# A change to a kernel

A Trainium2 kernel in Tile. Each change is traced through the code before it is run; then its result is given, and at the end why.

## The inputs

From the reference program:

~~~python
D_MODEL = 1024
BATCH = 1
SEQ = 512
DEPTH = 1
DEC_BATCH = 1
DEC_SEQ = 1024
PAST_LEN = 128
D_RNN = D_MODEL
N_LRU_HEADS = 8
LRU_BLOCK = D_RNN // N_LRU_HEADS
LRU_C = 8.0
CONV_A_WIDTH = 4
CONV_A_LEFT = 2
D_FNET = D_MODEL // 2
N_FNET_GROUPS = 4
FNET_GROUP = D_FNET // N_FNET_GROUPS
D_FF = 2816
CONV_F_WIDTH = 3
CONV_F_LEFT = 1
N_MOD = 6
RMS_EPS = 1e-6
D_IN = 2 * D_RNN + D_FNET + 2 * D_MODEL
kernel_name = "hybrid_rglru_fnet_convffn_encoder"
_drawn_inputs = setup_inputs
def setup_inputs(seed: int = 0) -> dict:
    key = jax.random.key(seed)
    ks = jax.random.split(key, 32)
    f32 = jnp.float32
    nrm = lambda k, shape, scale: jax.random.normal(k, shape, f32) * scale
    p = jax.random.uniform(ks[13], (DEPTH, 2, D_RNN), f32, 0.9, 0.999)
    return {
        'x_prompt': nrm(ks[0], (BATCH, SEQ, D_MODEL), 1.0),
        'x_sample': nrm(ks[1], (DEC_BATCH, DEC_SEQ, D_MODEL), 1.0),
        'c_prompt': nrm(ks[2], (BATCH, D_MODEL), 1.0),
        'c_sample': nrm(ks[3], (DEC_BATCH, D_MODEL), 1.0),
        'w_ada': nrm(ks[4], (DEPTH, D_MODEL, N_MOD * D_MODEL), D_MODEL ** -0.5),
        'b_ada': nrm(ks[5], (DEPTH, N_MOD * D_MODEL), 0.02),
        'g_pre_mix': 1.0 + nrm(ks[6], (DEPTH, D_MODEL), 0.02),
        'w_in': nrm(ks[7], (DEPTH, D_MODEL, D_IN), D_MODEL ** -0.5),
        'conv_w': nrm(ks[8], (DEPTH, CONV_A_WIDTH, D_RNN), CONV_A_WIDTH ** -0.5),
        'conv_b': nrm(ks[9], (DEPTH, D_RNN), 0.02),
        'w_lru_a': nrm(ks[10], (DEPTH, 2, N_LRU_HEADS, LRU_BLOCK, LRU_BLOCK), LRU_BLOCK ** -0.5),
        'b_lru_a': nrm(ks[11], (DEPTH, 2, D_RNN), 0.02),
        'w_lru_x': nrm(ks[12], (DEPTH, 2, N_LRU_HEADS, LRU_BLOCK, LRU_BLOCK), LRU_BLOCK ** -0.5),
        'b_lru_x': nrm(ks[14], (DEPTH, 2, D_RNN), 0.02),
        'lru_lambda': jnp.log(p) - jnp.log1p(-p),
        'w_a_out': nrm(ks[15], (DEPTH, D_RNN, D_MODEL), D_RNN ** -0.5),
        'w_b_out': nrm(ks[16], (DEPTH, D_FNET, D_MODEL), D_FNET ** -0.5),
        'w_o': nrm(ks[17], (DEPTH, D_MODEL, D_MODEL), D_MODEL ** -0.5),
        'g_post_mix': 1.0 + nrm(ks[18], (DEPTH, D_MODEL), 0.02),
        'g_pre_ffn': 1.0 + nrm(ks[19], (DEPTH, D_MODEL), 0.02),
        'w_up': nrm(ks[20], (DEPTH, D_MODEL, 2 * D_FF), D_MODEL ** -0.5),
        'ffn_conv_w': nrm(ks[21], (DEPTH, CONV_F_WIDTH, 2 * D_FF), CONV_F_WIDTH ** -0.5),
        'ffn_conv_b': nrm(ks[22], (DEPTH, 2 * D_FF), 0.02),
        'w_down': nrm(ks[23], (DEPTH, D_FF, D_MODEL), D_FF ** -0.5),
        'g_post_ffn': 1.0 + nrm(ks[24], (DEPTH, D_MODEL), 0.02),
    }
def setup_inputs(seed=0):
    import zlib
    import numpy as np
    out = dict(_drawn_inputs(seed))
    spreads = {}
    factors = {'g_pre_mix': 4.285,
     'conv_b': 2.863,
     'b_lru_a': 8.0,
     'b_lru_x': 8.0,
     'g_post_mix': 5.209,
     'g_pre_ffn': 13.772,
     'ffn_conv_b': 16.051,
     'g_post_ffn': 20.907}
    for name, (base, spread) in spreads.items():
        noise = np.random.default_rng([zlib.crc32(name.encode()), seed]).standard_normal(out[name].shape)
        drawn = base * np.exp(spread * noise) if base else spread * noise
        out[name] = __import__('jax').numpy.asarray(drawn.astype(out[name].dtype))
    for name, factor in factors.items():
        out[name] = (out[name] * factor).astype(out[name].dtype)
    return out
~~~

## The kernel

This version passes the check below. Parts that the changes do not touch are left out, as marked.

~~~python
import math
from contextlib import ExitStack
import numpy as np
import concourse.bass as bass
import concourse.tile as tile
from concourse import mybir
from concourse._compat import with_exitstack
F32 = mybir.dt.float32
F32R = mybir.dt.float32r
AF = mybir.ActivationFunctionType
ALU = mybir.AluOpType
PSUM = bass.MemoryType.PSUM
DRAM = bass.MemoryType.DRAM
D = 1024
KT = D // 128
HEADS = 8
DFF = 2816
FT = DFF // 128
GRP = 4
NPQ = 516
HALF = 258
WIDE = 1032
EPS = 1e-6
BIG_BUFS = 40
RAW_BUFS = 3
HL_BUFS = 4
AHEAD = 3
LOAD_AHEAD = 5
V_CONVW = 0
V_CONVB = 32
V_BLRU = 40
V_LAM = 72
V_GPM = 88
V_GOM = 96
V_GPF = 104
V_GOF = 112
V_BADA = 120
V_FW = 168
V_FB = 300
V_C = 344
V_END = 360
class Seq:
    def __init__(self, name, idx, n, x, y):
        self.name, self.idx, self.n, self.x, self.y = name, idx, n, x, y
        self.nf = 1024 // n
        self.tt = n // 128
        self.chunks = n // 512
        self.groups = KT // self.nf
        self.mirror = n == 1024
        self.pq_tiles = self.tt // 2 if self.mirror else self.tt
class Unit:
    def __init__(self, src, cols, mix=False, on_act=False, whole=True):
        self.src, self.cols, self.mix, self.on_act, self.whole = src, cols, mix, on_act, whole
        self.raw = self.hi = self.lo = None
class Step:
    def __init__(self, mm=None, post=None, unit=None, pre=None, loads=()):
        self.mm, self.post, self.unit, self.pre, self.loads = mm, post, unit, pre, loads
class Enc:
    def __init__(self, ctx, tc, a, outs):
        self.tc, self.nc, self.a = tc, tc.nc, a
        self.const = ctx.enter_context(tc.tile_pool(name="const", bufs=1))
        self.sb = ctx.enter_context(tc.tile_pool(name="sb", bufs=1))
        self.psp = ctx.enter_context(tc.tile_pool(name="psp", bufs=4, space=PSUM))
        self.dr = ctx.enter_context(tc.tile_pool(name="dr", bufs=1, space=DRAM))
        self.uid = 0
        self.late = []
        self.grow = {}
        self.cvec = {}
        self.now = 0
        self.p = Seq("p", 0, 512, a["x_prompt"], outs[0])
        self.s = Seq("s", 1, 1024, a["x_sample"], outs[1])
    def nm(self, s):
        self.uid += 1
        return f"{s}{self.uid}"
    def big(self, shape, dtype=F32, name="b"):
        return self.sb.tile(shape, dtype, tag="big", bufs=BIG_BUFS, name=self.nm(name))
    def small(self, cols=1):
        return self.sb.tile([128, cols], F32, tag="small", bufs=32, name=self.nm("sm"))
    def ps(self, shape):
        return self.psp.tile(shape, F32, tag="ps", bufs=4, name=self.nm("ps"))
    def dram(self, shape, name):
        return self.dr.tile(shape, F32, tag=name, name=name)
    def split(self, hi, lo, src, act=False, keep=None):
        nc = self.nc
        if act:
            nc.scalar.activation(out=hi, in_=src, func=AF.Copy)
        else:
            nc.vector.tensor_copy(hi, src)
        nc.vector.tensor_tensor(out=lo, in0=src[:, 0:keep], in1=hi[:, 0:keep].bitcast(F32), op=ALU.subtract)
    def split_all(self, pairs):
        nc = self.nc
        for out, src in pairs:
            nc.scalar.activation(out=out[:, 0, :], in_=src, func=AF.Copy)
        for out, src in pairs:
            nc.vector.tensor_tensor(out=out[:, 1, :], in0=src, in1=out[:, 0, :].bitcast(F32), op=ALU.subtract)
    def load_unit(self, u):
        u.raw = self.sb.tile([128, u.cols], F32, tag="raw", bufs=RAW_BUFS, name=self.nm("raw"))
        self.nc.sync.dma_start(out=u.raw, in_=u.src)
    def prep_unit(self, u):
        hl = self.sb.tile([128, 2, u.cols], F32R, tag="hl", bufs=HL_BUFS, name=self.nm("hl"))
        u.hi, u.lo = hl[:, 0, :], hl[:, 1, :]
        src = u.raw
        if u.mix:
            nc = self.nc
            src = self.big([128, u.cols], name="wb")
            ab = u.raw[:, 0:512].rearrange("p (s c) -> p s c", s=2)
            nc.vector.tensor_tensor(out=src[:, 0:256], in0=ab[:, 0, :], in1=ab[:, 1, :], op=ALU.add)
            nc.vector.tensor_tensor(out=src[:, 256:512], in0=ab[:, 1, :], in1=ab[:, 0, :], op=ALU.subtract)
            nc.vector.tensor_copy(src[:, 512:640], u.raw[:, 512:640])
        if u.mix:
            self.split(u.hi, u.lo[:, 0:512], src, keep=512)
            nc.vector.tensor_tensor(
                out=u.hi[64:96, 512:640], in0=src[64:96, 512:640], in1=u.hi[64:96, 512:640].bitcast(F32), op=ALU.subtract)
            return
        self.split(u.hi, u.lo, src, act=u.on_act)
    def defer(self, fn, d):
        self.late.append((self.now + d, fn))
    def begin(self, steps):
        self.steps = steps
        self.units = [s for s in steps if s.unit is not None or s.pre is not None]
        self.ld = self.pp = self.rl = 0
    def load_to(self, k):
        while self.ld < min(len(self.units), k):
            if self.units[self.ld].unit is not None:
                self.load_unit(self.units[self.ld].unit)
            self.ld += 1
    def prep_to(self, k):
        while self.pp < min(len(self.units), k):
            self.load_to(self.pp + 1)
            u = self.units[self.pp]
            if u.pre is not None:
                u.pre()
            if u.unit is not None and u.unit.whole:
                self.prep_unit(u.unit)
            self.pp += 1
            self.load_to(self.pp + RAW_BUFS)
    def emit(self):
        pos = 0
        for i, s in enumerate(self.steps):
            while self.rl < min(len(self.steps), i + LOAD_AHEAD + 1):
                for f in self.steps[self.rl].loads:
                    f()
                self.rl += 1
            self.load_to(self.pp + RAW_BUFS)
            self.prep_to(pos + AHEAD + 1)
            if s.unit is not None or s.pre is not None:
                pos += 1
            if s.mm is not None:
                s.mm()
            if s.post is not None:
                s.post()
            due = [f for t, f in self.late if t <= self.now]
            self.late = [(t, f) for t, f in self.late if t > self.now]
            for f in due:
                f()
            self.now += 1
    def flush(self):
        while self.late:
            due = [f for t, f in self.late if t <= self.now]
            self.late = [(t, f) for t, f in self.late if t > self.now]
            for f in due:
                f()
            self.now += 1
    def mmul(self, *args, **kw):
        self.nc.tensor.matmul(*args, **kw)
    def trans(self, *args):
        self.nc.tensor.transpose(*args)
    def passes(self, u, xh, xl):
        return ((u.hi, xh), (u.hi, xl), (u.lo, xh))
    def fm_mm(self, outs, u, col0, xh, xl, first=True, last=True):
        nk = len(xh)
        for k in range(nk):
            for q, (w, x) in enumerate(self.passes(u, xh, xl)):
                for out, cols in outs:
                    self.mmul(
                        out, lhsT=w[:, col0 + k * 128:col0 + (k + 1) * 128], rhs=x[k][:, cols],
                        start=(first and k == 0 and q == 0), stop=(last and k == nk - 1 and q == 2))
    def km_mm(self, outs, lhs, u, nk, ncol, first, last):
        for j in range(nk):
            for o, out in enumerate(outs):
                lh, ll = lhs(j, o)
                w = slice(j * ncol, (j + 1) * ncol)
                for q, (l, r) in enumerate(((lh, u.hi), (lh, u.lo), (ll, u.hi))):
                    self.mmul(
                        out, lhsT=l, rhs=r[:, w],
                        start=(first and j == 0 and q == 0), stop=(last and j == nk - 1 and q == 2))
    def fm_chunks(self, sq, ps, f, mirror=False):
        n = sq.n
        cols = [slice(0, 512), slice(n, n // 2, -1) if mirror else slice(512, 1024)]
        return [(ps[:, f, c * 512:(c + 1) * 512], cols[c]) for c in range(sq.chunks)]
    def fm_steps(self, sq, table, tiles, xh, xl, post, on_act=False, mirror=False):
        box = {}
        steps = []
        for f, m in enumerate(tiles):
            u = Unit(table[m], KT * 128, on_act=on_act)
            def mm(u=u, f=f):
                if f == 0:
                    box["ps"] = self.ps([128, sq.nf, sq.n])
                self.fm_mm(self.fm_chunks(sq, box["ps"], f, mirror), u, 0, xh(), xl())
            steps.append(Step(mm=mm, unit=u))
        steps[-1].post = lambda: post(box.pop("ps"))
        return steps
    def setup(self):
        nc, a = self.nc, self.a
        self.wxb = self.dram([KT, 128, NPQ], "wxb")
        self.ident = self.const.tile([128, 128], F32, name="ident")
        self.fold = self.const.tile([128, 130], F32, name="fold")
        self.vec = self.const.tile([128, V_END], F32, name="vec")
        self.ones = self.const.tile([128, 128], F32, name="ones")
        self.odd = self.const.tile([1, HALF], F32R, name="odd")
        self.mhalf = self.const.tile([128, 1], F32, name="mhalf")
        self.halfb = self.const.tile([128, 32], F32, name="halfb")
        self.k2 = self.const.tile([128, 16], F32, name="k2")
        self.nk4 = self.const.tile([128, 16], F32, name="nk4")
        self.mod = self.const.tile([128, 6, 2, 8], F32, name="mod")
        self.gs = self.const.tile([128, 2, 2, 8], F32, name="gs")
        self.gtg = self.const.tile([128, 2, 2, 8], F32, name="gtg")
        self.cact = self.const.tile([128, 8, 16, 2], F32, name="cact")
        nc.sync.dma_start(out=self.vec, in_=a["vec"])
        nc.sync.dma_start(out=self.ident, in_=a["ident"])
    def setup_vec(self):
# ... lines 222 to 230 left out
        sc = self.small(16)
        nc.scalar.activation(out=th, in_=c, func=AF.Tanh, scale=0.5)
        nc.vector.scalar_tensor_tensor(out=sc, in0=th, scalar=1.0, in1=c, op0=ALU.add, op1=ALU.mult)
        src = sc.rearrange("p (k o s) -> p k o s", o=1, s=2).to_broadcast([128, 8, 16, 2])
# ... lines 235 to 239 left out
        nc.scalar.activation(out=ab, in_=lam, func=AF.Abs)
        nc.scalar.activation(out=e, in_=ab, func=AF.Exp, scale=-1.0)
        nc.vector.tensor_scalar(out=den, in0=e, scalar1=2.0, scalar2=None, op0=ALU.add)
        nc.vector.reciprocal(out=den, in_=den)
# ... lines 244 to 254 left out
    def cond_step(self):
        nc = self.nc
        raw = []
        def ld():
            for s in range(2):
                raw.append(self.big([128, 1024], name="c"))
                nc.sync.dma_start(out=raw[s], in_=self.a["c"][s:s + 1, :].to_broadcast([128, 1024]))
        def post():
            for s in range(2):
                t = self.cvec[s] = self.big([128, 1024], name="cs")
                nc.scalar.activation(out=t, in_=raw[s], func=AF.Tanh, scale=0.5)
                nc.vector.scalar_tensor_tensor(out=t, in0=t, scalar=1.0, in1=raw[s], op0=ALU.add, op1=ALU.mult)
            raw.clear()
        return Step(loads=[ld], post=post)
    def ada_steps(self, job):
        nc = self.nc
        box = {}
        def ld(k):
            def f():
                box[k] = self.big([128, 1024], name="ada")
                nc.sync.dma_start(out=box[k], in_=self.a["w_adaT"][job - 2, k])
            return f
        def dot(k, s):
            def f():
                w = box.pop(k) if s else box[k]
                out = w if s else self.big([128, 1024], name="adap")
                nc.vector.scalar_tensor_tensor(
                    out=out, in0=w, scalar=0.5, in1=self.cvec[s], op0=ALU.mult, op1=ALU.mult,
                    accum_out=self.mod[:, job, s, k:k + 1])
            return f
# ... lines 285 to 304 left out
    def gate_rows(self, sub):
        nc = self.nc
        ps = self.ps([16, 128])
        self.trans(ps, self.gtg[:, sub].rearrange("p s k -> p (s k)"), self.ident)
        sb = self.sb.tile([16, 128], F32, tag="gaterow", bufs=1, name=self.nm("gr"))
        nc.vector.tensor_copy(sb, ps)
        self.grow[sub] = self.dram([16, 128], f"grow{sub}")
        self.defer(lambda: nc.sync.dma_start(out=self.grow[sub], in_=sb), 1)
    def gate_steps(self, sq, sub, box):
        def ld():
            box["gate"] = self.big([128, 1024], name="gate")
            src = self.grow[sub].rearrange("(s k) c -> s (k c)", s=2)[sq.idx:sq.idx + 1, :]
            self.nc.sync.dma_start(out=box["gate"], in_=src.to_broadcast([128, 1024]))
        return [Step(post=ld)]
    def fold_loads(self):
        nc = self.nc
        nc.sync.dma_start(out=self.fold, in_=self.a["fold"])
        tiles = []
        for g in range(4):
            tiles.append(self.big([128, 1024], name="wxbt"))
            nc.sync.dma_start(out=tiles[g], in_=self.a["wxbT"][g])
        return tiles
    def fold_in(self, tiles, out, ks):
        nc = self.nc
        for k in ks:
# ... lines 330 to 336 left out
            nc.scalar.activation(
                out=w[:, 0:256].rearrange("p (h g c) -> p h g c", h=2, g=2), in_=v[:, :, :, 0:64], func=AF.Copy)
            nc.scalar.activation(
                out=w[:, 260:516].rearrange("p (h g c) -> p h g c", h=2, g=2), in_=v[:, :, :, 64:128], func=AF.Copy)
            nc.vector.tensor_copy(
                w[:, 256:260].rearrange("p (h g c) -> p h g c", h=2, g=2), v[:, :, :, 128:129])
            out.append(w)
    def norm_rows(self, x, later):
# ... lines 345 to 349 left out
        self.rstd(rs, ss)
        def scale():
            if later:
                nc.scalar.activation(out=xn, in_=x, func=AF.Copy, scale=rs[:, 0:1])
            else:
                nc.vector.tensor_scalar(out=xn, in0=x, scalar1=rs[:, 0:1], scalar2=None, op0=ALU.mult)
        if later:
            self.defer(scale, 1)
        else:
            scale()
        return xn
    def rstd(self, rs, ss):
        nc = self.nc
        ms = self.small()
        nc.gpsimd.tensor_scalar(out=ms, in0=ss, scalar1=1.0 / D, scalar2=EPS, op0=ALU.mult, op1=ALU.add)
        nc.gpsimd.tensor_tensor(out=rs, in0=ms, in1=self.mhalf, op=ALU.pow)
    def h_steps(self, sq, src, sub, box, quads=False):
        nc = self.nc
# ... lines 368 to 370 left out
        def ld(t):
            def f():
                x = self.big([128, 1024], name="x")
                nc.sync.dma_start(out=x, in_=src[t * 128:(t + 1) * 128, :])
                rows.append(x)
            return f
        def norm(t):
            return lambda: xn.append(self.norm_rows(rows[t], True))
        def tr(g):
            def f():
# ... lines 381 to 386 left out
                n = sq.n
                mirror = sq.mirror and sub == 0
                w = n + 2 if mirror else n
                h = self.big([128, sq.nf, w], name="h")
                parts = [(slice(0, 512), slice(0, 512)), (slice(513, 1025), slice(1023, 511, -1))]
                for i in range(sq.nf):
                    k = g * sq.nf + i
                    for o, src in parts if mirror else [(slice(0, n), slice(0, n))]:
                        nc.scalar.activation(
                            out=h[:, i, o], in_=ps[:, i, src], func=AF.Identity,
                            scale=self.gs[:, sub, sq.idx, k:k + 1], bias=self.mod[:, 3 * sub, sq.idx, k:k + 1])
                if mirror:
                    nc.vector.tensor_copy(h[:, 0, 512:513], h[:, 0, 1024:1025])
# ... lines 400 to 403 left out
                hi = self.big([128, sq.nf, n + 2 if mirror else n], F32R, name="hh")
                lo = self.big([128, sq.nf, n + 2 if mirror else n], F32R, name="hl")
                self.split(hi[:, :, 0:w], lo[:, :, 0:w], h[:, :, 0:w])
                for i in range(sq.nf):
                    box["hi"].append(hi[:, i, :])
                    box["lo"].append(lo[:, i, :])
            def blocks(h):
                for c in range(2):
                    t = self.big([128, 2, 512], F32R, name="hx")
                    self.split(t[:, 0, :], t[:, 1, :], h[:, 0, c * 512:(c + 1) * 512])
                    box.setdefault((g // 4, c), []).append(t)
            return f
# ... lines 416 to 418 left out
    def lead_in(self, sq, src, jobs, hb, sizes):
        nc, a = self.nc, self.a
        hb["hi"], hb["lo"] = [], []
        x, xn, ada, w, ps, tr, sb = [], [], {}, {}, {}, {}, {}
        parts = [(sum(sizes[:i]), nk) for i, nk in enumerate(sizes)]
        def load(q):
# ... lines 425 to 427 left out
            for i in range(nk):
                ks = slice(i * KT // nk, (i + 1) * KT // nk)
                for v in (1, 0):
                    t = self.big([128, KT // nk, nk * 128], name="ada")
                    nc.sync.dma_start(out=t, in_=a["w_ada"][v, ks, :, cols].rearrange("k p c -> p k c"))
                    ada[q].append(t)
            for j, (nm, g, _) in enumerate(jobs):
                t = w[q, j] = self.big([128, sq.nf, nk * 128], name="lw")
                nc.sync.dma_start(
                    out=t, in_=a[nm][g * sq.nf:(g + 1) * sq.nf, :, cols].rearrange("m p c -> p m c"))
        def split_w(q, j, wait=False):
            cols = sq.nf * parts[q][1] * 128
            u = Unit(None, cols)
            u.hi = self.big([128, cols], F32R, name="lwh")
            u.lo = self.big([128, cols], F32R, name="lwl")
            raw = w[q, j].rearrange("p m c -> p (m c)")
            w[q, j] = u
            nc.vector.tensor_copy(u.hi, raw)
            low = lambda: nc.vector.tensor_tensor(out=u.lo, in0=raw, in1=u.hi.bitcast(F32), op=ALU.subtract)
            if wait:
                return low
            low()
        def ada_mm(q):
# ... lines 451 to 464 left out
            sb[q] = self.sb.tile([32 * ng, n], F32, tag="adasb", bufs=1, name=self.nm("adasb"))
            nc.vector.tensor_copy(sb[q], acc)
        def ada_out(q):
            k0, nk = parts[q]
            ng = 2 if nk % 2 else 4
            nb = 2 * nk // ng
            t = self.ps([128, nb, ng, 32])
            rows = sb.pop(q)
            for b in range(nb):
                self.trans(t[:, b].rearrange("p j r -> p (j r)"), rows[:, b * 128:(b + 1) * 128],
# ... lines 475 to 487 left out
        def turn(q, i):
            k0, nk = parts[q]
            nk = min(2, nk - i)
            tr[q, i] = self.ps([128, nk, 512])
            for f in range(nk):
                k = k0 + i + f
                for t in range(4):
                    self.trans(tr[q, i][:, f, t * 128:(t + 1) * 128], xn[t][:, k * 128:(k + 1) * 128], self.ident)
        def modulate(q, i, then=None):
# ... lines 497 to 499 left out
            hi = self.big([128, nk, 512], F32R, name="hh")
            lo = self.big([128, nk, 512], F32R, name="hl")
            t = tr.pop((q, i))
            for f in range(nk):
                k = k0 + i + f
                nc.scalar.activation(
                    out=h[:, f, :], in_=t[:, f, :], func=AF.Identity,
                    scale=self.gs[:, 0, sq.idx, k:k + 1], bias=self.mod[:, 0, sq.idx, k:k + 1])
            for f in range(nk):
                self.split(hi[:, f, :], lo[:, f, :], h[:, f, :])
                hb["hi"].append(hi[:, f, :])
                hb["lo"].append(lo[:, f, :])
                if f == 0 and then is not None:
                    then()
        taps = self.fold_loads()
# ... lines 515 to 533 left out
        for q, (k0, nk) in enumerate(parts):
            for i in range(6):
                j, f = divmod(i, 2)
                if q == 0 and f == 0:
                    ps[j] = self.ps([128, 2, 512])
                ks = slice(k0, k0 + nk)
                self.fm_mm([(ps[j][:, f, :], slice(0, 512))], w[q, j], f * nk * 128, hb["hi"][ks], hb["lo"][ks],
                           first=q == 0, last=q == last)
                if q == last:
# ... lines 543 to 545 left out
                    continue
                if i == 1 and q < last - 1:
                    load(q + 2)
                    if q == last - 2:
# ... lines 550 to 557 left out
                if i == 2:
                    ada_out(q + 1)
                if i in (3, 4) and 2 * (i - 3) < parts[q + 1][1]:
                    turn(q + 1, 2 * (i - 3))
                    modulate(q + 1, 2 * (i - 3))
    def conv_a(self, sq, ps, g, box):
# ... lines 564 to 566 left out
        for f in range(sq.nf):
            m = g * sq.nf + f
            w = self.vec[:, V_CONVW + 4 * m:V_CONVW + 4 * m + 4]
            nc.scalar.activation(
                out=xc[:, f, :], in_=ps[:, f, :], func=AF.Identity, scale=w[:, 2:3],
                bias=self.vec[:, V_CONVB + m:V_CONVB + m + 1])
        for tap, o in ((0, slice(2, n)), (1, slice(1, n)), (3, slice(0, n - 1))):
# ... lines 574 to 580 left out
        hi = self.big([128, sq.nf, n], F32R, name="xch")
        lo = self.big([128, sq.nf, n], F32R, name="xcl")
        self.split(hi, lo, xc)
        box[g] = (xc, hi, lo)
    def lru_step(self, sq, g, box, hs):
        nc = self.nc
        n, nf = sq.n, sq.nf
        cols = nf * 512
        u = Unit(self.a["w_lru_" + sq.name][g], cols)
        th = {}
        def mm():
            xc, hi, lo = box[g]
            for d in range(2):
                for ty in range(2):
# ... lines 595 to 599 left out
                    for f in range(nf):
                        b = (d * 2 + ty) * 8 + g * nf + f
                        nc.scalar.activation(out=t[:, f, :], in_=ps[:, f, :], func=AF.Tanh, scale=0.5,
                                             bias=self.halfb[:, b:b + 1])
                    th[d, ty] = t
            for d in range(2):
                r = th[d, 0]
                ea = self.big([128, nf, n], name="ea")
                for f in range(nf):
                    k = d * 8 + g * nf + f
                    nc.scalar.activation(out=ea[:, f, :], in_=r[:, f, :], func=AF.Exp,
                                         scale=self.nk4[:, k:k + 1], bias=self.nk4[:, k:k + 1])
                    nc.scalar.activation(out=r[:, f, :], in_=r[:, f, :], func=AF.Tanh,
                                         scale=self.k2[:, k:k + 1], bias=self.k2[:, k:k + 1])
                nc.scalar.activation(out=r, in_=r, func=AF.Relu)
                th[d, 2], th[d, 3] = ea, r
        def s1():
            xc = box[g][0]
            for d in range(2):
                i = th[d, 1]
                nc.vector.scalar_tensor_tensor(out=i, in0=i, scalar=1.0, in1=xc, op0=ALU.add, op1=ALU.mult)
            for d in range(2):
                i = th[d, 1]
                nc.vector.scalar_tensor_tensor(out=i, in0=th[d, 2], scalar=1.0, in1=i, op0=ALU.add, op1=ALU.mult)
        def s2():
            for d in range(2):
                nc.scalar.activation(out=th[d, 3], in_=th[d, 3], func=AF.Sqrt, scale=0.25)
        def s3():
            for d in range(2):
# ... lines 629 to 641 left out
        def post():
            self.defer(s1, 0)
            self.defer(s2, 1)
            self.defer(s3, 1)
        return Step(mm=mm, post=post, unit=u)
    def spill_post(self, dst):
        def post(ps):
            t = self.big(list(ps.shape), name="sg")
            self.nc.scalar.activation(out=t, in_=ps, func=AF.Tanh, scale=0.5)
            self.defer(lambda: self.nc.sync.dma_start(out=dst, in_=t.rearrange("p f n -> p (f n)")), 1)
        return post
    def mix_heads(self, sq, hb, hs, sig, lead=0):
        xh, xl = (lambda: hb["hi"]), (lambda: hb["lo"])
        xc = {}
        def tiles(g):
            return range(g * sq.nf, (g + 1) * sq.nf)
        def proj(nm, g, post):
            return self.fm_steps(sq, self.a[nm], tiles(g), xh, xl, post, on_act=sq.nf == 1, mirror=sq.mirror)
        fill = [(nm, g, self.spill_post(sig[w, g])) for g in range(sq.groups) for w, nm in enumerate(("w_ga", "w_gb"))]
        jobs = []
        for g in range(sq.groups):
# ... lines 663 to 674 left out
    def ya_steps(self, sq, hb, hs, yb):
# ... lines 676 to 678 left out
        def post(ps, g):
            gl = self.big([128, sq.nf, sq.n], name="gl")
            nc.scalar.activation(out=gl, in_=ps, func=AF.Gelu_apprx_tanh)
            nc.vector.scalar_tensor_tensor(out=gl, in0=hs[g], scalar=0.5, in1=gl, op0=ALU.mult, op1=ALU.mult)
            hs.pop(g)
            hi = self.big([128, sq.nf, sq.n], F32R, name="yh")
            lo = self.big([128, sq.nf, sq.n], F32R, name="yl")
            self.split(hi, lo, gl, act=True)
            for f in range(sq.nf):
                yb["hi"].append(hi[:, f, :])
                yb["lo"].append(lo[:, f, :])
        for g in range(sq.groups):
            tiles = range(g * sq.nf, (g + 1) * sq.nf)
            steps += self.fm_steps(sq, self.a["w_ya"], tiles, lambda: hb["hi"], lambda: hb["lo"],
                                   lambda ps, g=g: post(ps, g), on_act=True, mirror=sq.mirror)
        steps[-1].post, last = None, steps[-1].post
        def done():
            last()
            hb.clear()
        steps[-1].post = done
        return steps
    def pq_steps(self, sq, hb, pq):
# ... lines 701 to 705 left out
        for t0 in range(0, sq.pq_tiles, per):
            for half in range(2):
                box = {}
                for k0 in range(0, KT, 4):
                    src = self.wxb[k0:k0 + 4, :, half * HALF:(half + 1) * HALF].rearrange("k p c -> p k c")
                    u = Unit(src, 4 * HALF)
                    def mm(u=u, k0=k0, t0=t0, box=box):
                        if k0 == 0:
                            box["ps"] = [self.ps([128, 2, 512]) for _ in range(2)]
                        outs = [box["ps"][o // 2][:, o % 2, 0:HALF] for o in range(4)]
                        def lhs(j, o):
                            a = (t0 + o // 2) * 128 + o % 2 * (n // 2) if sq.mirror else (t0 + o) * 128
                            return [hb[w][k0 + j][:, a:a + 128] for w in ("hi", "lo")]
                        self.km_mm(outs, lhs, u, 4, HALF, k0 == 0, k0 == KT - 4)
                    def post(t0=t0, half=half, box=box):
# ... lines 721 to 723 left out
                        cols = slice(half * HALF, (half + 1) * HALF)
                        if not sq.mirror:
                            self.split_all([(pq[t0 + i][:, :, cols], box["ps"][i // 2][:, i % 2, 0:HALF])
                                            for i in range(per)])
                            return
                        for i in range(per):
# ... lines 730 to 733 left out
                            e = self.big([128, HALF], name="pe")
                            nc.scalar.activation(out=b, in_=ps[:, 1, 0:HALF], func=AF.Copy)
                            np_ = HALF if half == 0 else 4 * 64 + 4 - HALF
                            if t == 0:
# ... lines 738 to 743 left out
                            if np_ < HALF:
                                nc.vector.tensor_tensor(
                                    out=e[:, np_:], in0=a[:, np_:], in1=b[:, np_:], op=ALU.subtract)
                            self.split(q[:, 0, :], q[:, 1, :], e, act=True)
                        if sq.mirror and t0 == 0 and half == 1:
                            r = row.pop("f")
                            pq["row"] = self.big([1, 2, 260], F32R, name="rowhl")
                            nc.vector.tensor_scalar(
                                out=r, in0=r, scalar1=0.5 / math.sqrt(n), scalar2=None, op0=ALU.mult)
                            self.split(pq["row"][:, 0, :], pq["row"][:, 1, :], r)
                    steps.append(Step(mm=mm, unit=u, post=post if k0 else None))
        return steps
    def dft_steps(self, sq, pq, z):
# ... lines 757 to 761 left out
        for c in range(nch):
            for name, cols in parts:
                box = {}
                u = Unit(self.a[f"{name}_{sq.name}"][c], nk * HALF)
                def mm(u=u, name=name, cols=cols, box=box):
                    box["ps"] = [self.ps([128, 2, 512]) for _ in range((len(cols) + 1) // 2)]
                    outs = [box["ps"][o // 2][:, o % 2, 0:HALF] for o in range(len(cols))]
                    def lhs(j, o):
                        q = pq[j][:, :, cols[o]:cols[o] + 128]
                        return q[:, 0, :], q[:, 1, :]
                    edge = sq.mirror and name == "cos"
                    self.km_mm(outs, lhs, u, nk, HALF, True, not edge)
                    if edge:
                        for o, out in enumerate(outs):
# ... lines 776 to 778 left out
                def post(c=c, name=name, cols=cols, box=box):
# ... lines 780 to 785 left out
                    if len(cols) == 3:
                        e = box["ps"][1][96:128, 0, 0:HALF]
                        for r in (0, 64):
                            nc.scalar.activation(out=z["edge"][r:r + 32, at], in_=e, func=AF.Copy)
                    self.split_all([(z[name, o][:, :, at], box["ps"][0][:, o, 0:HALF]) for o in range(2)])
                    if len(cols) == 3:
# ... lines 792 to 795 left out
        def done():
            last()
            pq.clear()
        steps[-1].post = done
        return steps
    def merge_steps(self, sq, yb, z, sig, mg):
# ... lines 802 to 806 left out
        for g in range(sq.groups):
            box = {}
            def ld(w, g=g, box=box):
                def f():
                    box[w] = self.big([128, nf, n], name="sg")
                    nc.sync.dma_start(out=box[w].rearrange("p f n -> p (f n)"), in_=sig[w, g])
                return f
            def mm_b(u, f, box=box):
                if f == 0:
                    box["u"], box["v"] = self.ps([128, 2, 512]), self.ps([128, 2, 512])
                for key, name, c0 in (("u", "cos", 0), ("v", "sin", 256)):
# ... lines 818 to 820 left out
                    for k in range(2):
                        x = z[name, k]
                        for q, (w, x) in enumerate(self.passes(u, x[:, 0, :], x[:, 1, :])):
                            for out, cols in outs:
                                self.mmul(out, lhsT=w[:, c0 + k * 128:c0 + (k + 1) * 128], rhs=x[:, cols],
                                          start=(k == 0 and q == 0), stop=(key == "v" and k == 1 and q == 2))
                    if key == "u":
                        for out, cols in outs:
                            self.mmul(out, lhsT=u.hi[0:96, 512:640], rhs=z["edge"][:, cols], start=False, stop=True)
            def join(g=g, box=box):
                if "m" in box and "y" in box:
                    m = mg[g] = box.pop("m")
                    nc.vector.tensor_tensor(out=m, in0=m, in1=box.pop("y"), op=ALU.add)
            def post_b(box=box, join=join):
                vs = self.big([128, 2, HALF], name="vs")
                y = self.big([128, nf, n], name="yb")
                uu, vv = box.pop("u"), box.pop("v")
                nc.scalar.activation(out=vs, in_=vv[:, :, 0:HALF], func=AF.Copy)
                if nf == 1:
                    nc.vector.tensor_tensor(
# ... lines 841 to 856 left out
            def post_a(ps, box=box, join=join):
                m = box["m"] = self.big([128, nf, n], name="mg")
                nc.vector.scalar_tensor_tensor(
                    out=m, in0=box.pop(0), scalar=1.0, in1=ps, op0=ALU.add, op1=ALU.mult)
                join()
            bs = []
            for f in range(nf):
                u = Unit(self.a["w_b"][g * nf + f], 640, mix=True, on_act=False)
                bs.append(Step(mm=lambda u=u, f=f, mm_b=mm_b: mm_b(u, f), unit=u))
            bs[-1].post = post_b
            as_ = self.fm_steps(sq, self.a["w_a"], range(g * nf, (g + 1) * nf),
                                lambda: yb["hi"], lambda: yb["lo"], post_a, on_act=True)
            first, second = (as_, bs) if g == 0 else (bs, as_)
            first[0].loads = [ld(1), ld(0)]
            steps += first + second
        steps[-1].post, last = None, steps[-1].post
        def done():
            last()
            yb.clear()
            z.clear()
        steps[-1].post = done
        return steps
    def rows_steps(self, sq, table, act, gate, src, dst, last=False, fsrc=None):
# ... lines 880 to 882 left out
        for t0 in range(0, sq.tt, 4):
            rows, sums, xres = {}, {}, {}
            for half in range(2):
                box, held = {}, []
                for ku in range(nku):
                    u = Unit(table[half, ku], 1024, on_act=True)
                    hold = {}
                    def pre(ku=ku, hold=hold, t0=t0):
                        hi = self.big([128, 2, 512], F32R, name="ah")
                        lo = self.big([128, 2, 512], F32R, name="al")
                        if sq.nf == 2:
                            self.split(hi, lo, act[ku], act=True)
                        else:
                            for j in range(2):
                                self.split(hi[:, j, :], lo[:, j, :],
                                           act[2 * ku + j][:, 0, t0 * 128:t0 * 128 + 512], act=True)
                        hold["x"] = (hi, lo)
                    def mm(u=u, ku=ku, hold=hold, box=box):
                        if ku == 0:
                            box["ps"] = [self.ps([128, 2, 512]) for _ in range(2)]
                        outs = [box["ps"][o // 2][:, o % 2, :] for o in range(4)]
                        hi, lo = hold.pop("x")
                        def lhs(j, o):
                            return hi[:, j, o * 128:(o + 1) * 128], lo[:, j, o * 128:(o + 1) * 128]
                        self.km_mm(outs, lhs, u, 2, 512, ku == 0, ku == nku - 1)
                    loads = []
                    if fsrc is not None and t0 == 0 and half == 0:
                        def ldf(k):
                            def f():
                                act[k] = self.big([128, 1, 1024], name="fq")
                                nc.sync.dma_start(out=act[k][:, 0, :], in_=fsrc[k])
                            return f
                        loads = [ldf(2 * ku + j) for j in range(2)]
                    if half == 1 and ku == nku - 1:
                        def ldx(o, t0=t0, xres=xres):
                            def f():
                                xres[o] = self.big([128, 1024], name="xr")
                                nc.sync.dma_start(out=xres[o], in_=src[(t0 + o) * 128:(t0 + o + 1) * 128, :])
                            return f
                        loads = [ldx(o) for o in range(4)]
                    def evict(os, half=half, box=box, rows=rows, sums=sums):
                        for o in os:
# ... lines 925 to 928 left out
                            junk = self.sb.tile([128, 512], F32, tag="junk", bufs=1, name=self.nm("junk"))
                            nc.scalar.activation(
                                out=junk, in_=p, func=AF.Square, accum_out=sums[o][:, half:half + 1])
                            nc.gpsimd.tensor_scalar(
                                out=sums[o][:, half:half + 1], in0=sums[o][:, half:half + 1], scalar1=1.0 / D,
                                scalar2=sums[o][:, 0:1] if half else EPS, op0=ALU.mult, op1=ALU.add)
                        for o in os:
                            p = box["ps"][o // 2][:, o % 2, :]
                            cols = slice(half * 512, (half + 1) * 512)
                            nc.vector.tensor_tensor(
                                out=rows[o][:, cols], in0=p, in1=gate["gate"][:, cols], op=ALU.mult)
                    def finish(o, rows=rows, sums=sums, xres=xres, t0=t0, split=False):
                        rs = self.small()
                        nc.gpsimd.tensor_tensor(out=rs, in0=sums[o][:, 1:2], in1=self.mhalf, op=ALU.pow)
                        pieces = (slice(0, 512), slice(512, 1024)) if split else (slice(0, 1024),)
                        def out():
                            r, x = rows[o], xres.pop(o)
                            for c in pieces:
                                nc.vector.scalar_tensor_tensor(
                                    out=r[:, c], in0=r[:, c], scalar=rs[:, 0:1], in1=x[:, c], op0=ALU.mult, op1=ALU.add)
                                nc.sync.dma_start(out=dst[(t0 + o) * 128:(t0 + o + 1) * 128, c], in_=r[:, c])
                        return out
                    def post(half=half, evict=evict, finish=finish):
                        evict((0, 1))
                        evict((2, 3))
                        if half == 1:
                            for o in range(4):
                                self.defer(finish(o), o // 2 + 1)
                    if last and t0 == sq.tt - 4 and half == 1 and ku >= nku - 2:
                        held.append((u, hold))
                        if ku == nku - 1:
                            def mm(box=box, held=held, evict=evict, finish=finish):
                                outs = [box["ps"][o // 2][:, o % 2, :] for o in range(4)]
                                for o in (0, 2, 1, 3):
                                    for i, (v, h) in enumerate(held):
                                        hi, lo = h["x"]
                                        def lhs(j, _):
                                            sl = slice(o * 128, (o + 1) * 128)
                                            return hi[:, j, sl], lo[:, j, sl]
                                        self.km_mm(outs[o:o + 1], lhs, v, 2, 512, False, i == 1)
                                    evict((o,))
                                    finish(o, split=o == 3)()
# ... lines 971 to 981 left out
            def join(j=j, box=box):
                for r in range(2):
                    t = box[r] = self.big([128, 2, 512], name="hq")
                    for c in range(2):
                        x = hb[r, c][j].bitcast(F32)
                        nc.vector.tensor_tensor(out=t[:, c, :], in0=x[:, 0, :], in1=x[:, 1, :], op=ALU.add)
            def sums(box=box):
                (b11, b12), (b21, b22) = [[box[r][:, c, :] for c in range(2)] for r in range(2)]
                for r in range(2):
                    box["t", r] = self.big([128, 2, 512], name="tq")
                t1, t3 = box["t", 0][:, 0, :], box["t", 0][:, 1, :]
                t2, t4 = box["t", 1][:, 0, :], box["t", 1][:, 1, :]
                nc.vector.tensor_tensor(out=t1, in0=b12, in1=b11, op=ALU.subtract)
                nc.vector.tensor_tensor(out=t3, in0=b22, in1=b12, op=ALU.subtract)
                nc.vector.tensor_tensor(out=t2, in0=b22, in1=t1, op=ALU.subtract)
                nc.vector.tensor_tensor(out=t4, in0=b21, in1=t2, op=ALU.subtract)
                for key, t in (("t1", t1), ("t3", t3), ("t2", t2), ("t4", t4)):
                    box[key] = t
            def parts(keys, box=box):
                def f():
                    for key in keys:
                        x = self.big([128, 2, 512], F32R, name="hx")
                        self.split(x[:, 0, :], x[:, 1, :], box[key], act=True)
                        hb.setdefault(key, []).append(x)
                return f
            def both(join=join, sums=sums):
                join()
                sums()
            steps += [Step(post=both), Step(post=parts(("t1", "t2", "t3", "t4")))]
        return steps
    def up_quads(self, sq, hb, dst, plain):
# ... lines 1013 to 1015 left out
        def finish(g, ca, cb):
            box = {}
            def centre(c, m, key):
                def f():
                    box[key] = self.big([128, 1024], name="cf")
                    nc.scalar.activation(
                        out=box[key], in_=c, func=AF.Identity, scale=self.vec[:, V_FW + 3 * m + 1:V_FW + 3 * m + 2],
                        bias=self.vec[:, V_FB + m:V_FB + m + 1])
                return f
            def tap(c, m, key, t):
                def f():
                    o, i = (slice(1, 1024), slice(0, 1023)) if t == 0 else (slice(0, 1023), slice(1, 1024))
                    nc.vector.scalar_tensor_tensor(
                        out=box[key][:, o], in0=c[:, i], scalar=self.vec[:, V_FW + 3 * m + t:V_FW + 3 * m + t + 1],
                        in1=box[key][:, o], op0=ALU.mult, op1=ALU.add)
                return f
            def act():
                nc.scalar.activation(out=box["a"], in_=box["a"], func=AF.Gelu_apprx_tanh)
            def out():
                nc.vector.tensor_tensor(out=box["b"], in0=box["b"], in1=box["a"], op=ALU.mult)
                nc.sync.dma_start(out=dst[g], in_=box["b"])
# ... lines 1037 to 1042 left out
            def mm_all(u, c0, box=box):
                ps = box["ps"] = self.ps([128, 1, 1024])
                for k in range(KT):
                    for q, (w, i) in enumerate(((u.hi, 0), (u.hi, 1), (u.lo, 0))):
                        for c in range(2):
                            self.mmul(
                                ps[:, 0, c * 512:(c + 1) * 512], lhsT=w[:, k * 128:(k + 1) * 128],
                                rhs=hb[k // 4, c][k % 4][:, i, :],
                                start=(k == 0 and q == 0), stop=(k == KT - 1 and q == 2))
            def post_g(box=box, g=g):
                acc = self.conv_f(sq, box["ps"], FT + g)
                nc.scalar.activation(out=acc, in_=acc, func=AF.Gelu_apprx_tanh)
                box["g"] = acc
            def post_v(box=box, g=g):
                acc = self.conv_f(sq, box["ps"], g)
                nc.vector.tensor_tensor(out=acc, in0=acc, in1=box.pop("g"), op=ALU.mult)
                nc.sync.dma_start(out=dst[g], in_=acc[:, 0, :])
# ... lines 1060 to 1064 left out
        for g in range(plain, FT):
            ua, ub = (Unit(table[m], KT * 128, whole=False) for m in (FT + g, g))
            b, w = {}, {}
            def part(i, src, w=w):
                if ring["n"] % 2 == 0:
                    ring["t"] = self.sb.tile([128, 2, 1024], F32R, tag="hl", bufs=HL_BUFS, name=self.nm("wq"))
                h = ring["n"] % 2
                ring["n"] += 1
                t = ring["t"][:, :, h * 512:(h + 1) * 512]
                hi, lo = w[i] = t[:, 0, :], t[:, 1, :]
                nc.scalar.activation(out=hi, in_=src, func=AF.Copy)
                self.defer(lambda: nc.vector.tensor_tensor(out=lo, in0=src, in1=hi.bitcast(F32), op=ALU.subtract), 0)
            def pre(i, ua=ua, ub=ub, b=b, part=part):
                a1, a2 = (slice(0, 512), slice(512, 1024))
                def add(key, x, y, op):
                    pair = "s12" if key in ("s1", "s2") else "s34"
                    if pair not in b:
                        b[pair] = self.big([128, 2, 512], name="wsum")
                    t = b[key] = b[pair][:, key in ("s2", "s4"), :]
                    nc.vector.tensor_tensor(out=t, in0=x, in1=y, op=op)
                    return t
# ... lines 1086 to 1102 left out
            def mm(i, x, ps, half, b=b, w=w):
                def f():
                    if i in (0, 2):
                        b[ps] = self.ps([128, 2, 512])
                    hi, lo = w.pop(i)
                    for j in range(KT // 2):
                        for q, (l, r) in enumerate(((hi, 0), (hi, 1), (lo, 0))):
                            self.mmul(
                                b[ps][:, half, :], lhsT=l[:, j * 128:(j + 1) * 128], rhs=hb[x][j][:, r, :],
                                start=(i < 4 and j == 0 and q == 0), stop=(i in (1, 4, 5, 6) and j == KT // 2 - 1 and q == 2), skip_group_check=True)
                return f
# ... lines 1114 to 1144 left out
        def done():
            last()
            hb.clear()
# ... lines 1148 to 1174 left out
            def post_g(ps, g=g, box=box):
                acc = self.conv_f(sq, ps, FT + g * sq.nf)
                nc.scalar.activation(out=acc, in_=acc, func=AF.Gelu_apprx_tanh)
                box["g"] = acc
            def post_v(ps, g=g, box=box):
                acc = self.conv_f(sq, ps, g * sq.nf)
                nc.vector.tensor_tensor(out=acc, in0=acc, in1=box.pop("g"), op=ALU.mult)
                fo[g] = acc
# ... lines 1183 to 1187 left out
        def done():
            last()
            hb.clear()
        steps[-1].post = done
        return steps
def weave(main, side, at, stride):
    out = []
    side = list(side)
    for i, s in enumerate(main):
        if i >= at and (i - at) % stride == 0 and side:
            out.append(side.pop(0))
        out.append(s)
    return out + side
def place(main, side, at):
    out = []
    side = list(side)
    at = sorted(at)
    for i, s in enumerate(main):
        while at and at[0] <= i and side:
            at.pop(0)
            out.append(side.pop(0))
        out.append(s)
    return out + side
@with_exitstack
def encoder(ctx: ExitStack, tc: tile.TileContext, a, outs):
    nc = tc.nc
    e = Enc(ctx, tc, a, outs)
# ... lines 1215 to 1218 left out
    with tc.manual_schedule():
# ... lines 1220 to 1228 left out
        fo = {q: {} for q in "ps"}
        def mix(q, heads):
            out = heads
            out += e.pq_steps(q, h1[q.name], pq[q.name])
            out += e.ya_steps(q, h1[q.name], hs[q.name], yb[q.name])
            out += e.dft_steps(q, pq[q.name], z[q.name])
            return out
# ... lines 1236 to 1277 left out
def _fold():
    g = D // 2 // GRP
    j = np.arange(g)[:, None]
    c = np.arange(g // 2)[None, :]
    ang = 2.0 * np.pi * ((j * c) % g) / g
    m = np.zeros((g, 130))
    m[:, 0:64] = np.cos(ang)
    m[:, 64:128] = np.sin(ang)
    m[:, 128] = np.where(np.arange(g) % 2 == 0, 1.0, -1.0)
    return (m / math.sqrt(g)).astype(np.float32)
def _fm(w):
    k, m = w.shape
    return np.ascontiguousarray(w.reshape(k // 128, 128, m // 128, 128).transpose(2, 1, 0, 3)).reshape(m // 128, 128, k)
def _km(w):
    k = w.shape[0]
    v = w.reshape(k // 256, 2, 128, 2, 512).transpose(3, 0, 2, 1, 4)
    return np.ascontiguousarray(v).reshape(2, k // 256, 128, 1024)
def _cols(v):
    return np.ascontiguousarray(v).reshape(-1, 128).T
# ... lines 1297 to 1341 left out
def kernel(**inputs):
# ... lines 1343 to 1346 left out
    for name, v in layouts(inputs).items():
        arrays[f"in_{name}_dram"] = v
        a[name] = nc.dram_tensor(f"in_{name}_dram", v.shape, mybir.dt.from_np(v.dtype), kind="ExternalInput").ap()
    outs = [nc.dram_tensor(f"out_{i}_dram", (n, D), F32, kind="ExternalOutput").ap() for i, n in enumerate((512, 1024))]
# ... lines 1351 to 1356 left out
~~~

## The check

Each version is built for the chip and then run in the instruction-level simulator with its race detector on. The run must end, and the outputs must be finite and agree with the reference within bounds. A version can fail by a data race, a semaphore race, a deadlock, NaN or inf, wrong values, a read of memory that it has not written, or a refusal by the build. The simulator fills memory that was never written with NaN and refuses most reads of bytes that still belong to an earlier tile. Tile gives a tile its slot at its first write; tiles of one tag take their slots in the order in which the code first writes them, while other ready work may be reordered; a deadlock over slots is found when the kernel is built. The race detector takes semaphore waits and drains, with what follows from them, as order. Queue order serves between TensorE's matmuls and transposes, except in the row-tile case below; on another engine it does not order a compute instruction's write after an earlier compute instruction's read, whatever the distance. It also counts as data races, when nothing orders them, two engines on one PSUM bank and 32-partition quadrant, reads included; two matmuls from different row tiles of one tiling mode into one bank and quadrant; and two Pool instructions in which different Q7 cores both read or both write the same 16 partitions, the cores being counted from each operand's start partition. A wait on an engine's compute instruction covers its earlier compute instructions. Most reads of SBUF or PSUM bytes last written under another tensor's name are refused, padding included.

## Change 1, to the kernel above

~~~diff
--- before.py
+++ after.py
@@ -112,7 +112,12 @@
             nc.vector.tensor_tensor(
                 out=u.hi[64:96, 512:640], in0=src[64:96, 512:640], in1=u.hi[64:96, 512:640].bitcast(F32), op=ALU.subtract)
             return
-        self.split(u.hi, u.lo, src, act=u.on_act)
+        if u.on_act:
+            self.nc.scalar.activation(out=u.hi, in_=src, func=AF.Copy)
+            self.nc.scalar.activation(out=u.lo, in_=src, func=AF.Copy, scale=-1.0)
+            self.nc.gpsimd.dma_start(out=u.lo, in_=src, accum_op=ALU.add)
+            return
+        self.split(u.hi, u.lo, src)
     def defer(self, fn, d):
         self.late.append((self.now + d, fn))
     def begin(self, steps):
~~~

### Trace

1. The diff has one hunk, in `prep_unit`. For a non-mix unit with `u.on_act`, `split(..., act=True)` (ACT copy to `hi`, VectorE subtract to `lo`) becomes three instructions: an ACT Copy to `u.hi`, an ACT Copy with `scale=-1.0` to `u.lo`, and `gpsimd.dma_start(out=u.lo, in_=src, accum_op=ALU.add)`. It touches tag `raw` (3 slots) and tag `hl` (4 slots, F32R). No PSUM, shape or tag changes. Other units still call `split` with act=False, as `u.on_act` is false there.

2. Which units take the path? These include `fm_steps` with `on_act` true (`proj` for `sq.nf == 1`, `w_ya`, `w_a`) and `rows_steps` with `Unit(table[half, ku], 1024, on_act=True)`. Each has 1024 columns, so `src = u.raw` is [128,1024] F32 and `u.lo = hl[:, 1, :]` is [128,1024] F32R. Mix units return earlier and have `on_act=False`.

3. Is the arithmetic right? `hi = r(src)`, and the second Copy gives `lo = -r(src)`, since rounding is symmetric in sign. Adding `src` gives `src - r(src)`, the old value of `lo`. This holds if the add takes the unrounded F32 source. If the transfer rounded the source to F32R before adding, `lo` would become 0 and the three-pass product would lose its correction. The printed lines do not say which order applies.

4. Order across engines: the DMA reads and writes `u.lo` after an ACT write, and TensorE reads it later as `w` in `passes`. Tile follows the accesses to the tile and generates the semaphores; the DMA's own full count covers its landing. Nothing else writes `u.lo` in between, so the Trainium skill's warning about an accumulate losing another write meets no second writer.

5. Can slots run into a cycle? Unit 0 takes raw slot 0, units 1 and 2 take slots 1 and 2, and unit 3's load reuses slot 0. In `prep_to` it comes after unit 0's prep: `self.load_to(self.pp + RAW_BUFS)` follows `prep_unit`. It therefore waits on an accumulate already issued. A middle unit k frees for k+3 in the same way, and the last load is bounded by `len(self.units)`. For `hl`, with `AHEAD = 3`, preps reach pos+3 before step pos's matmuls: four live units in four slots, as before. No cycle appears.

6. Operand legality: accumulation during DMA, and a cast to a float32r destination, both belong to GpSimd (SWDGE), as the Trainium skill's DMA page states, so the issuing queue fits. Whether the builder takes accumulate and cast together is not stated.

7. What else does a SWDGE DMA need? The skill's DMA and SBUF pages place its descriptor rings in an SBUF carveout, 16 KiB per partition, leaving about 208 KiB. Every other printed `dma_start` is on `nc.sync`, which needs no ring. Does this kernel leave the carveout free?

8. Add it in bytes per partition. `big`: the pq wb tiles need at least 4104 (`h` of 1026 columns), so 40 × 4104 = 164,160. `raw`: 1032 columns (`Unit(src, 4 * HALF)`) gives 4128 × 3 = 12,384. `hl`: 2 × 1032 × 4 = 8256, × 4 = 33,024. `small`: 16 columns, 64 × 32 = 2048. `junk`: 2048. `gaterow`: 512. Constants: 512 + 520 + 1440 + 512 + 1032 + 4 + 128 + 64 + 64 + 384 + 128 + 128 + 1024 = 5940. The sum is 220,116, before `adasb` and padding.

9. That total exceeds about 212,800 by about 7,300 bytes and stays under 229,376 (224 KiB). The original passes, so it cannot be built with the full 16 KiB carveout: at most 9,260 bytes remain. This settles the count: the ring space was cut down or removed, in left-out lines of `kernel`. One [128,1024] transfer needs few descriptors per engine, so a small ring would suffice, while an absent one would not.

10. Step 8 named "pq wb tiles" for the 4104 figure; the deciding tile is the mirror `h`, and the sum is unchanged.

11. Weighing: races, slots and sign close. The first fault to be met would be at the build: the first GpSimd DMA in a kernel whose layout has given up the standard descriptor carveout, with accumulate into float32r besides. The source-rounding question of step 3 ranks behind it as wrong values. The forecast is a refusal by the build, with doubt because the allocation line is left out.

Verdict before the run: the build refuses it (chance of passing: 27 in 100).

### Result

The version passed the check. It also gave the right result on a Trainium2 chip.

## Why change 1 passed

A near version deadlocked:

~~~text
DeadlockException: Deadlock detected!
Tile raw321_2209 (needed by I-2210, InstDMACopy from kernel.py::98) is waiting for a slot of tag 'raw' of pool 'sb' (bufs=6); all of that tag's slots are held by raw286_1979, raw293_2021, raw298_2057, raw305_2099, raw310_2134, raw317_2175.
Tile ps347_2364 (needed by I-2365, InstMatmult from kernel.py::173) is waiting for a slot of tag 'ps' of pool 'psp' (bufs=4); all of that tag's slots are held by ps319_2180, ps331_2257, ps332_2258, ps340_2317.
If the tiles on a line above must be live at the same time, raise bufs= for their tag or give some of them another tag.
  line 1359, in kernel: with tile.TileContext(nc) as tc:
~~~

From that version to this one:

~~~diff
--- before.py
+++ after.py
@@ -22,6 +22,6 @@
 WIDE = 1032
 EPS = 1e-6
-BIG_BUFS = 37
-RAW_BUFS = 6
+BIG_BUFS = 40
+RAW_BUFS = 3
 HL_BUFS = 4
 AHEAD = 3
@@ -98,12 +98,4 @@
         self.nc.sync.dma_start(out=u.raw, in_=u.src)
     def prep_unit(self, u):
-        if u.on_act and not u.mix:
-            nc = self.nc
-            hl = self.sb.tile([128, 2, u.cols], F32R, tag="hl", bufs=HL_BUFS, name=self.nm("hl"))
-            u.hi, u.lo = hl[:, 0, :], u.raw.bitcast(F32R)
-            nc.scalar.activation(out=hl[:, 0, :], in_=u.raw, func=AF.Copy)
-            nc.scalar.activation(out=hl[:, 1, :], in_=u.raw, func=AF.Copy, scale=-1.0)
-            nc.gpsimd.dma_start(out=u.raw, in_=hl[:, 1, :].bitcast(F32), accum_op=ALU.add)
-            return
         hl = self.sb.tile([128, 2, u.cols], F32R, tag="hl", bufs=HL_BUFS, name=self.nm("hl"))
         u.hi, u.lo = hl[:, 0, :], hl[:, 1, :]
@@ -121,5 +113,10 @@
                 out=u.hi[64:96, 512:640], in0=src[64:96, 512:640], in1=u.hi[64:96, 512:640].bitcast(F32), op=ALU.subtract)
             return
-        self.split(u.hi, u.lo, src, act=u.on_act)
+        if u.on_act:
+            self.nc.scalar.activation(out=u.hi, in_=src, func=AF.Copy)
+            self.nc.scalar.activation(out=u.lo, in_=src, func=AF.Copy, scale=-1.0)
+            self.nc.gpsimd.dma_start(out=u.lo, in_=src, accum_op=ALU.add)
+            return
+        self.split(u.hi, u.lo, src)
     def defer(self, fn, d):
         self.late.append((self.now + d, fn))
~~~

The likeliest break was the raw ring. The deciding rule, from the code and the message, is that a raw slot must be released by work that does not wait for anything written on `nc.sync` behind the load that reuses it.

At step `pos`, `self.prep_to(pos + AHEAD + 1)` preps up to unit pos+3, then `self.load_to(self.pp + RAW_BUFS)` loads up to pos+6. With three slots, that load reuses the slot of pos+3. Its readers, two ACT copies and the accumulate, are already written. They need only an `hl` slot: unit pos+3 takes that of pos-1, whose matmuls are written. `u.hi, u.lo = hl[:, 0, :], hl[:, 1, :]` keeps matmuls off raw.

The near version set `u.lo` to `u.raw.bitcast(F32R)`, so `lo` kept the raw slot until the matmuls. With six slots the load of pos+9 also needs the slot of pos+3, but those matmuls come three steps later. More slots do not help, because the same constant sets the load distance. The message shows this: the load into raw321_2209 waits on six held raws, and a matmul waits for `ps`. Likely a later DMA on `nc.sync`, needed to free a `ps` tile, sits behind the blocked load; the message does not name that link.

GpSimd issue is legal: the Trainium skill's DMA page gives accumulate and cast to SWDGE.

The trace in hindsight. Step 11 went wrong: "The first fault to be met would be at the build". It took step 9's inference that "the ring space was cut down or removed" and assumed the builder would then refuse a GpSimd DMA. Step 9 itself allowed that "a small ring would suffice"; no printed line or page supports a refusal, and step 6 had found the issuing engine right. The build, simulator and chip all accepted it.

The sums recount to 220,116, about 7,300 over and 9,260 left; they show only that a full 16 KiB does not fit beside these pools.

Step 5 closed the real risk correctly but briefly: it did not say that the accumulate waits on ACT copies, which wait on an `hl` slot already freed by written matmuls. Step 3's rounding doubt did not materialise: the version gave right values in the simulator and on the chip. Step 10 changes no sum, but its "the deciding tile is the mirror `h`" is not settled: the tile behind `pq[t0 + i][:, :, cols]` spans 2 × 516 columns, 4128 bytes, and its tag is not printed, so the sum is a lower bound.

To carry over. When a weight-staging change moves a matmul operand or adds a DMA, check for each ring that the last reader of the reused slot does not wait for anything written behind the load that reuses it on that load's queue. A tight space sum alone does not forecast a refusal of a GpSimd accumulate.
